# A change to a kernel

A Trainium2 kernel in Tile for eight cores. Each change is traced through the code before it is run; then its result is given, and at the end why.

## The inputs

From the reference program:

~~~python
D_MODEL = 1024
BATCH = 1
SEQ = 512
DEPTH = 1
LRU_HEADS = 8
LRU_BLOCK = D_MODEL // 8
D_LRU = LRU_HEADS * LRU_BLOCK
CONV_GROUPS = 4
D_CONV = CONV_GROUPS * (D_MODEL // 8)
D_MIX = D_LRU + D_CONV
D_IN = 2 * D_LRU + 3 * D_CONV
IN_SPLITS = (D_LRU, 2 * D_LRU, 2 * D_LRU + D_CONV, 2 * D_LRU + 2 * D_CONV)
LRU_CONV_W = 4
LRU_PADS = ((LRU_CONV_W - 1, 0), (0, LRU_CONV_W - 1))
LRU_C = 8.0
SHORT_CONV_W = 3
PEER_HEADS = 8
PEER_QDIM = 256
PEER_HALF = PEER_QDIM // 2
N_KEYS = 128
N_EXPERTS = N_KEYS * N_KEYS
PEER_TOPK = 16
PEER_CHUNK = 128
LN_EPS = 1e-5
RMS_EPS = 1e-6
ALPHA = (2.0 * DEPTH) ** 0.25
BETA = (8.0 * DEPTH) ** -0.25
kernel_name = "hymba_griffin_shortconv_peer_encoder_block"
_drawn_inputs = setup_float32
def setup_float32(seed: int = 0) -> dict:
    key = jax.random.key(0)
    ks = jax.random.split(key, 28)
    f32 = jnp.float32
    L = DEPTH
    def nrm(k, shape, scale):
        return jax.random.normal(k, shape, f32) * scale
    a0 = jax.random.uniform(ks[10], (L, 2, D_LRU), f32, minval=0.9, maxval=0.999)
    p = a0 ** (1.0 / LRU_C)
    lam = jnp.log(p) - jnp.log1p(-p)
    return {
        "x": nrm(ks[0], (BATCH, SEQ, D_MODEL), 1.0),
        "ln_emb_g": 1.0 + nrm(ks[1], (D_MODEL,), 0.02),
        "ln_emb_b": nrm(ks[2], (D_MODEL,), 0.02),
        "w_in": nrm(ks[3], (L, D_MODEL, D_IN), D_MODEL ** -0.5),
        "lru_conv_w": nrm(ks[4], (L, 2, LRU_CONV_W, D_LRU), LRU_CONV_W ** -0.5),
        "lru_conv_b": nrm(ks[5], (L, 2, D_LRU), 0.01),
        "lru_wa": nrm(ks[6], (L, 2, LRU_HEADS, LRU_BLOCK, LRU_BLOCK), LRU_BLOCK ** -0.5),
        "lru_ba": nrm(ks[7], (L, 2, D_LRU), 0.01),
        "lru_wx": nrm(ks[8], (L, 2, LRU_HEADS, LRU_BLOCK, LRU_BLOCK), LRU_BLOCK ** -0.5),
        "lru_bx": nrm(ks[9], (L, 2, D_LRU), 0.01),
        "lru_lambda": lam,
        "conv_w": nrm(ks[11], (L, SHORT_CONV_W, D_CONV), SHORT_CONV_W ** -0.5),
        "norm_lru_g": 1.0 + nrm(ks[12], (L, D_LRU), 0.02),
        "norm_conv_g": 1.0 + nrm(ks[13], (L, D_CONV), 0.02),
        "w_out": nrm(ks[14], (L, D_MIX, D_MODEL), BETA * D_MIX ** -0.5),
        "ln1_g": 1.0 + nrm(ks[15], (L, D_MODEL), 0.02),
        "ln1_b": nrm(ks[16], (L, D_MODEL), 0.02),
        "peer_wq": nrm(ks[17], (L, D_MODEL, PEER_HEADS * PEER_QDIM), D_MODEL ** -0.5),
        "peer_k1": nrm(ks[18], (L, N_KEYS, PEER_HALF), PEER_HALF ** -0.5),
        "peer_k2": nrm(ks[19], (L, N_KEYS, PEER_HALF), PEER_HALF ** -0.5),
        "peer_u": nrm(ks[20], (L, N_EXPERTS, D_MODEL), D_MODEL ** -0.5),
        "peer_v": nrm(ks[21], (L, N_EXPERTS, D_MODEL), BETA),
        "ln2_g": 1.0 + nrm(ks[22], (L, D_MODEL), 0.02),
        "ln2_b": nrm(ks[23], (L, D_MODEL), 0.02),
    }
def setup_float32(seed=0):
    import zlib
    import numpy as np
    out = dict(_drawn_inputs(seed))
    spreads = {}
    factors = {'lru_ba': 20.279, 'lru_bx': 6.741, 'norm_conv_g': 2.694, 'ln2_g': 7.967, 'ln2_b': 8.217}
    for name, (base, spread) in spreads.items():
        noise = np.random.default_rng([zlib.crc32(name.encode()), seed]).standard_normal(out[name].shape)
        drawn = base * np.exp(spread * noise) if base else spread * noise
        out[name] = __import__('jax').numpy.asarray(drawn.astype(out[name].dtype))
    for name, factor in factors.items():
        out[name] = (out[name] * factor).astype(out[name].dtype)
    return out
def setup_inputs():
    return {k: jnp.asarray(v).astype(jnp.bfloat16) for k, v in setup_float32(0).items()}
~~~

## The kernel

This version passes the check below.

~~~python
from contextlib import ExitStack
import concourse.bass as bass
import concourse.tile as tile
from concourse import mybir
from concourse.masks import make_identity
AF = mybir.ActivationFunctionType
ALU = mybir.AluOpType
AX = mybir.AxisListType
F32 = mybir.dt.float32
BF = mybir.dt.bfloat16
I32 = mybir.dt.int32
FH = mybir.dt.float16
U32 = mybir.dt.uint32
ALPHA = 2.0 ** 0.25
GROUPS = [list(range(8))]
C8 = ("core_a", "core_b", "hbm")
NEG = -3.0e38
def input_shard_spec():
    return {
        "lru_wa": (None, None, C8, None, None),
        "lru_wx": (None, None, C8, None, None),
        "lru_conv_w": (None, None, None, C8),
        "lru_conv_b": (None, None, C8),
        "lru_ba": (None, None, C8),
        "lru_bx": (None, None, C8),
        "lru_lambda": (None, None, C8),
        "conv_w": (None, None, C8),
        "norm_lru_g": (None, C8),
        "norm_conv_g": (None, C8),
        "peer_u": (None, C8, None),
        "peer_v": (None, C8, None),
    }
def kernel(tc, ins, outs):
    nc = tc.nc
    out = outs[0]
    V, A, P, T = nc.vector, nc.scalar, nc.gpsimd, nc.tensor
    pid = nc.sync.partition_id()
    D = nc.sync.dma_start
    es = ExitStack()
    es.enter_context(tc.manual_schedule())
    P0 = es.enter_context(tc.sbuf_pool(name="p0", bufs=1))
    PS = es.enter_context(tc.psum_pool(name="ps", bufs=2))
    def mm(name):
        return PS.tile([128, 512], F32, name=name, tag="mm", bufs=4)
    def sm(name):
        return PS.tile([128, 512], F32, name=name, tag="sm", bufs=2)
    def tp(name, dt=BF):
        return PS.tile([128, 1024], dt, name=name, tag="tp", bufs=2)
    identf = P0.tile([128, 128], F32, name="identf")
    identb = P0.tile([128, 128], BF, name="identb")
    onesf = P0.tile([128, 128], F32, name="onesf")
    onesb = P0.tile([128, 1], BF, name="onesb")
    identh = P0.tile([128, 128], FH, name="identh")
    sel64 = P0.tile([128, 64], BF, name="sel64")
    f64 = P0.tile([128, 64], F32, name="f64")
    f32_ = P0.tile([128, 32], F32, name="f32")
    f16 = P0.tile([128, 16], F32, name="f16")
    pair2 = P0.tile([128, 2, 64], F32, name="pair2")
    pair4 = P0.tile([64, 4, 16], F32, name="pair4")
    sel4 = P0.tile([128, 4, 64], BF, name="sel4")
    pairc = P0.tile([64, 16, 4], F32, name="pairc")
    fq = P0.tile([64, 16], F32, name="fq")
    g2c = P0.tile([64, 256], BF, name="g2c")
    b2c = P0.tile([64, 256], BF, name="b2c")
    sel32 = P0.tile([128, 2, 32], BF, name="sel32")
    iotaI = P0.tile([128, 128], I32, name="iotaI")
    iota16 = P0.tile([128, 16], BF, name="iota16")
    hmask = P0.tile([128, 2], BF, name="hmask")
    yr = P0.tile([128, 8, 64], FH, name="yr")
    ycr = P0.tile([128, 9, 64], FH, name="ycr")
    str_ = P0.tile([128, 8, 2], F32, name="str")
    H1T = P0.tile([128, 8, 8, 64], FH, name="H1T")
    UT = P0.tile([128, 16, 8, 128], BF, name="UT")
    h1 = P0.tile([128, 512], F32, name="h1")
    hT = P0.tile([128, 8, 64], FH, name="hT")
    h1c = P0.tile([64, 4, 256], F32, name="h1c")
    g2 = P0.tile([64, 256], BF, name="g2")
    b2 = P0.tile([64, 256], BF, name="b2")
    kk = P0.tile([128, 2, 128], BF, name="kk")
    kT = P0.tile([128, 2, 128], BF, name="kT")
    rq = es.enter_context(tc.sbuf_pool(name="wqp", bufs=1, side="right"))
    wq = rq.tile([128, 8, 2048], BF, name="wq")
    wqf = wq[:].rearrange("p a c -> p (a c)")
    rs = ExitStack()
    W = rs.enter_context(tc.sbuf_pool(name="wp", bufs=1, side="right"))
    brow = W.tile([2, 4, 512], BF, name="brow")
    selq = W.tile([2, 2, 64], BF, name="selq")
    wol = W.tile([128, 8, 1024], BF, name="wol")
    woc = W.tile([128, 4, 1024], BF, name="woc")
    hres = W.tile([128, 512], F32, name="hres")
    e1 = ExitStack()
    E = e1.enter_context(tc.sbuf_pool(name="early", bufs=1))
    make_identity(nc, identf[:])
    V.tensor_copy(identb[:], identf[:])
    V.tensor_copy(selq[:], identb[0:2, 0:2].unsqueeze(2).to_broadcast([2, 2, 64]))
    zt = P0.tile([128, 512], BF, name="zt")
    V.memset(zt[:], 0.0)
    VG = E.tile([16, 128], BF, name="VG")
    VR = E.tile([12, 128], BF, name="VR")
    VS = E.tile([9, 128], BF, name="VS")
    xt = E.tile([128, 4, 1024], BF, name="xt")
    win = E.tile([128, 8, 448], BF, name="win")
    wiv = ins["w_in"][0].rearrange("(a p) c -> p a c", p=128)
    def x_load(i):
        D(out=xt[:, i, :], in_=ins["x"][0, i * 128:(i + 1) * 128, :])
    V.memset(VS[:], 0.0)
    vrl = [
        (VR[0:8, :], ins["lru_conv_w"][0].rearrange("d k c -> (d k) c")),
        (VR[8:10, :], ins["lru_conv_b"][0]),
        (VR[10:12, :], ins["lru_lambda"][0]),
        (VS[0:2, :], ins["lru_ba"][0]),
        (VS[2:4, :], ins["lru_bx"][0]),
        (VS[4:5, :], ins["norm_lru_g"][:, :]),
        (VS[5:8, 0:64], ins["conv_w"][0]),
        (VS[8:9, 0:64], ins["norm_conv_g"][:, :]),
    ]
    for o, i_ in vrl:
        nc.gpsimd.dma_start(out=o, in_=i_)
    nc.scalar.dma_start(out=VG[0:8, :], in_=ins["ln_emb_g"][:].rearrange("(r c) -> r c", r=8))
    nc.scalar.dma_start(out=VG[8:16, :], in_=ins["ln_emb_b"][:].rearrange("(r c) -> r c", r=8))
    x_load(0)
    x_load(1)
    x_load(2)
    x_load(3)
    D(out=win[:, :, 0:128], in_=wiv[:, :, bass.ds(pid * 128, 128)])
    wa = E.tile([128, 2, 128], BF, name="wa")
    wx = E.tile([128, 2, 128], BF, name="wx")
    D(out=wa[:], in_=ins["lru_wa"][0].rearrange("d h i j -> i (d h) j"))
    for n, off in enumerate((2560, 3072)):
        D(out=win[:, :, 256 + n * 64:320 + n * 64], in_=wiv[:, :, bass.ds(pid * 64 + off, 64)])
    D(out=wx[:], in_=ins["lru_wx"][0].rearrange("d h i j -> i (d h) j"))
    D(out=win[:, :, 128:256], in_=wiv[:, :, bass.ds(pid * 128 + 1024, 128)])
    D(out=win[:, :, 384:448], in_=wiv[:, :, bass.ds(pid * 64 + 2048, 64)])
    def bcast(t, ap, q):
        n = 1024 // q
        D(out=t[:], in_=ap.rearrange("(q c) -> q c", q=q).unsqueeze(1).to_broadcast([q, t.shape[0] // q, n]))
    un = [UT[:, j].rearrange("p a b -> p (a b)") for j in range(16)]
    def u_load(j):
        D(out=un[j], in_=ins["peer_u"][0, j * 128:(j + 1) * 128, :])
    def u_pe(j, tag="tp", bufs=2):
        ps = PS.tile([128, 1024], BF, name="ups", tag=tag, bufs=bufs)
        for dt in range(8):
            T.transpose(ps[:, dt * 128:(dt + 1) * 128], un[j][:, dt * 128:(dt + 1) * 128], identb[:])
        return ps[:].rearrange("p (a b) -> p a b", a=8)
    def u_tile(j, eng):
        src = u_pe(j)
        if eng is A:
            A.copy(UT[:, j, :, :], src)
        else:
            V.tensor_copy(UT[:, j, :, :], src)
    xo = E.tile([128, 512], BF, name="xo")
    for n in range(2):
        D(out=xo[n * 64:(n + 1) * 64, :], in_=ins["x"][0, bass.ds(pid * 64, 64), n * 512:(n + 1) * 512])
    for j in range(4):
        u_load(j)
    D(out=kk[:, 0, :], in_=ins["peer_k1"][0])
    D(out=kk[:, 1, :], in_=ins["peer_k2"][0])
    D(out=woc[:], in_=ins["w_out"][0, 1024:1536, :].rearrange("(r p) d -> p r d", p=128))
    for n in range(2):
        D(out=wol[:, n * 4:(n + 1) * 4, :],
          in_=ins["w_out"][0, n * 512:(n + 1) * 512, :].rearrange("(r p) d -> p r d", p=128))
    for k, v in enumerate((ins["ln_emb_g"][:], ins["ln_emb_b"][:], ins["ln1_g"][0], ins["ln1_b"][0])):
        D(out=brow[:, k, :], in_=v.rearrange("(q c) -> q c", q=2))
    u_load(4)
    u_load(5)
    u_load(6)
    wqv = ins["peer_wq"][0].rearrange("(a p) c -> p a c", p=128)
    def q_cols(t, dt, n):
        return t[:, dt, :].rearrange("p (g n c) -> p g n c", g=2, n=2)[:, :, n, :]
    def q_load(dt, n):
        D(out=q_cols(wq[:], dt, n), in_=q_cols(wqv, dt, n))
    V.memset(onesf[:], 1.0)
    V.memset(onesb[:], 1.0)
    eps = P0.tile([128, 2], F32, name="eps")
    V.memset(eps[:, 0:1], 1e-5)
    V.memset(eps[:, 1:2], 1e-6)
    warm = P0.tile([128, 2], F32, name="warm")
    V.memset(warm[:], 1.0)
    A.activation(warm[:, 0:1], warm[:, 1:2], AF.Sqrt)
    def ln_var1(m, pair, name):
        n = m.shape[0]
        ps = sm(name + "p")
        T.matmul(ps[0:n, 0:2], pair[:].rearrange("p a b -> p (a b)"), m[:], start=True, stop=True)
        return ps
    def ln_var2(pool, ps, name, n=128):
        r = pool.tile([n, 2], F32, name=name + "r")
        V.tensor_scalar(r[:, 0:1], ps[0:n, 0:1], ps[0:n, 0:1], ps[0:n, 1:2], ALU.mult, ALU.subtract)
        A.activation(r[:, 0:1], r[:, 0:1], AF.Sqrt, scale=-1.0, bias=eps[0:n, 0:1])
        return ps[0:n, 0:1], r
    def ln_rstd(mr):
        mu, r = mr
        V.reciprocal(r[:, 1:2], r[:, 0:1])
        return mu, r[:, 1:2]
    def busy(n):
        ps = sm("busy")
        for _ in range(n):
            T.matmul(ps[:], identb[:], zt[:], start=True, stop=True)
    def spread(k):
        ps = mm("spread")
        T.matmul(ps[:], selq[:].rearrange("q a b -> q (a b)"), brow[:, k, :], start=True, stop=True)
        return ps
    ones2 = E.tile([5, 128], BF, name="ones2")
    V.memset(ones2[:], 0.0)
    V.memset(ones2[0:2, :], 1.0)
    GB = E.tile([128, 8, 5], BF, name="GB")
    gb16 = E.tile([128, 16], BF, name="gb16")
    V.memset(GB[:], 0.0)
    wg = E.tile([128, 8, 448], BF, name="wg")
    def wscale(c0, n, d0=0, d1=8):
        P.tensor_tensor(wg[:, d0:d1, c0:c0 + n], win[:, d0:d1, c0:c0 + n],
                        gb16[:, d0:d1].unsqueeze(2).to_broadcast([128, d1 - d0, n]), ALU.mult)
    mv = E.tile([128, 4, 2], F32, name="mv")
    xT = E.tile([128, 8, 512], BF, name="xT")
    st = E.tile([128, 4, 2, 6], F32, name="st")
    busy(3)
    sq0 = E.tile([128, 512], BF, name="sq0")
    s0 = E.tile([128, 2], F32, name="s0")
    A.activation(sq0[:], xt[:, 0, 512:1024], AF.Identity, accum_out=s0[:, 0:1])
    A.activation(sq0[:], xt[:, 0, 512:1024], AF.Square, accum_out=s0[:, 1:2])
    P.memset(st[:, 0, 1, 0:1], 512.0)
    for i in range(4):
        if i >= 2:
            busy(2)
        ps = tp("xps")
        for dt in range(8):
            T.transpose(ps[:, dt * 128:(dt + 1) * 128], xt[:, i, dt * 128:(dt + 1) * 128], identb[:])
        A.copy(xT[:, :, i * 128:(i + 1) * 128], ps[:].rearrange("p (a b) -> p a b", a=8))
        for s in range(1 if i == 0 else 2):
            V.bn_stats(st[:, i, s, :], xt[:, i, s * 512:(s + 1) * 512])
        if i == 2:
            V.bn_aggr(mv[:, 0, :], st[:, 0].rearrange("p a b -> p (a b)")[:, 0:9])
        if i > 1:
            V.bn_aggr(mv[:, i - 1, :], st[:, i - 1])
        if i == 1:
            vps = PS.tile([128, 1024], BF, name="vps", tag="sm", bufs=2)
            T.transpose(vps[:, 0:16], VG[:], identb[0:16, 0:16])
            V.tensor_copy(gb16[:], vps[:, 0:16])
            P.tensor_scalar(st[:, 0, 1, 1:2], s0[:, 0:1], 1.0 / 512, None, ALU.mult)
            P.tensor_tensor(s0[:, 0:1], st[:, 0, 1, 1:2], s0[:, 0:1], ALU.mult)
            P.tensor_tensor(st[:, 0, 1, 2:3], s0[:, 1:2], s0[:, 0:1], ALU.subtract)
            P.tensor_scalar(GB[:, :, 2], gb16[:, 0:8], -1.0, None, ALU.mult)
            P.tensor_scalar(GB[:, :, 3], gb16[:, 0:8], -1.0, None, ALU.mult)
            P.tensor_copy(GB[:, :, 4], gb16[:, 8:16])
    V.bn_aggr(mv[:, 3, :], st[:, 3])
    wscale(0, 128, 0, 4)
    wscale(0, 128, 4, 8)
    wscale(256, 128)
    busy(2)
    vps2 = PS.tile([128, 1024], BF, name="vps2", tag="sm", bufs=2)
    T.transpose(vps2[:, 0:12], VR[:], identb[0:12, 0:12])
    std = E.tile([128, 4], F32, name="std")
    A.activation(std[:], mv[:, :, 1], AF.Sqrt, bias=eps[:, 0:1])
    VC = E.tile([128, 21], F32, name="VC")
    hb = E.tile([128, 4], F32, name="hb")
    dw = E.tile([128, 8, 128], BF, name="dw")
    dwc = E.tile([64, 3, 64], BF, name="dwc")
    def col(i, n=128):
        return VC[0:n, i:i + 1]
    def dwk(k0, k1):
        for k in range(k0, k1):
            V.tensor_scalar(dw[:, k, :], identb[:], col(k), None, ALU.mult)
    st5 = E.tile([128, 4, 5], BF, name="st5")
    V.tensor_copy(VC[:, 0:12], vps2[:, 0:12])
    V.tensor_copy(st5[:, :, 2], mv[:, :, 0])
    V.tensor_tensor(st5[:, :, 3], mv[:, :, 0], st5[:, :, 2], ALU.subtract)
    rstd = E.tile([128, 4], F32, name="rstd")
    V.reciprocal(rstd[:], std[:])
    V.tensor_copy(st5[:, :, 0], rstd[:])
    V.tensor_copy(st5[:, :, 4], std[:])
    V.tensor_tensor(st5[:, :, 1], rstd[:], st5[:, :, 0], ALU.subtract)
    dwk(0, 2)
    CB = E.tile([5, 448], BF, name="CB")
    rowsb = E.tile([5, 512], BF, name="rowsb")
    Rb = E.tile([128, 512], F32, name="Rb")
    def cproj(c0, n):
        ps = sm("cps")
        for dt in range(8):
            T.matmul(ps[0:5, 0:n], GB[:, dt, :], win[:, dt, c0:c0 + n], start=dt == 0, stop=dt == 7)
        return ps
    def cstore(ps, c0, n):
        A.copy(CB[:, c0:c0 + n], ps[0:5, 0:n])
    def zmore(ps, c0, n, d0, d1=8):
        for dt in range(d0, d1):
            T.matmul(ps[0:n, :], wg[:, dt, c0:c0 + n], xT[:, dt, :], start=dt == 0, stop=False)
    def zbegin(c0, n, name, d1=8):
        ps = mm(name)
        zmore(ps, c0, n, 0, d1)
        return ps
    def zend(ps, c0, n):
        T.matmul(ps[0:n, :], CB[:, c0:c0 + n], rowsb[:], start=False, stop=True)
        return ps
    cstore(cproj(0, 128), 0, 128)
    spl = E.tile([128, 2], F32, name="spl")
    A.activation(spl[:], VC[:, 10:12], AF.Softplus, scale=-1.0)
    zx = zbegin(0, 128, "zx", 4)
    rps = tp("rps")
    for i in range(4):
        T.transpose(rps[0:5, i * 128:(i + 1) * 128], st5[:, i, :], identb[:])
    zmore(zx, 0, 128, 4, 7)
    V.tensor_copy(rowsb[:], rps[0:5, 0:512])
    c4 = E.tile([128, 2], F32, name="c4")
    Rps = mm("Rps")
    T.matmul(Rps[:], ones2[:], rowsb[:], start=True, stop=True)
    zmore(zx, 0, 128, 7)
    zend(zx, 0, 128)
    A.copy(Rb[:], Rps[:])
    A.activation(warm[:, 0:1], warm[:, 1:2], AF.Exp)
    cstore(cproj(256, 128), 256, 128)
    dwk(2, 4)
    V.tensor_tensor(f64[:], identf[:, 0:64], identf[:, 64:128], ALU.add)
    V.tensor_scalar(pair2[:], f64[:].unsqueeze(1).to_broadcast([128, 2, 64]), 1.0 / 1024, None, ALU.mult)
    vps3 = tp("vps3")
    T.transpose(vps3[:, 0:9], VS[:], identb[0:9, 0:9])
    zcx = PS.tile([128, 512], F32, name="zcx", tag="tp", bufs=2)
    zmore(zcx, 256, 128, 0, 1)
    col1 = tc.collective(replica_groups=GROUPS, shared_outs=[yr[:], ycr[0:64, 1:9, :], ycr[64:128, 0:8, :], str_[:], H1T[:]], sems=4)
    cc = col1.__enter__()
    sy, sc_, sst, sh = cc.sems
    xrp = E.tile([128, 518], FH, name="xrp")
    P.iota(iotaI[:], [[1, 128]], base=0, channel_multiplier=0)
    P.iota(iota16[:], [[1, 16]], base=0, channel_multiplier=0, allow_small_or_imprecise_dtypes=True)
    P.memset(xrp[:, 0:3], 0.0)
    P.memset(xrp[:, 515:518], 0.0)
    V.tensor_tensor(xrp[:, 3:515], zx[:], Rb[:], ALU.mult)
    dwk(4, 8)
    V.tensor_copy(VC[:, 12:21], vps3[:, 0:9])
    V.tensor_scalar(hb[:], VC[:, 12:16], 0.5, None, ALU.mult)
    V.tensor_scalar(c4[:], spl[:], -4.0, None, ALU.mult)
    R2 = E.tile([64, 512], F32, name="R2")
    wscale(128, 128)
    wscale(384, 64)
    P.tensor_tensor(R2[:], Rb[0:64, :], Rb[0:64, :], ALU.mult)
    pp = E.tile([64, 514], FH, name="pp")[:]
    for k in range(3):
        P.tensor_scalar(dwc[:, k, :], identb[0:64, 0:64], col(17 + k, 64), None, ALU.mult)
    P.memset(pp[:, 0:1], 0.0)
    P.memset(pp[:, 513:514], 0.0)
    xc = E.tile([128, 2, 512], FH, name="xc")
    pcv = []
    for d in range(2):
        ps = mm("cv")
        for k in range(4):
            o = k + 3 * d
            T.matmul(ps[:], dw[:, d * 4 + k, :], xrp[:, o:o + 512], start=k == 0, stop=k == 3)
        pcv.append(ps)
    A.activation(xc[:, 0, :], pcv[0][:], AF.Identity, bias=col(8))
    V.tensor_scalar(xc[:, 1, :], pcv[1][:], col(9), None, ALU.add)
    xtf = xt[:].rearrange("p a b -> p (a b)")
    th = xtf[:, 0:2048].bitcast(F32).rearrange("p (k t) -> p k t", k=2)
    uu = xtf[:, 2048:3072].bitcast(FH).rearrange("p (k t) -> p k t", k=2)
    ah = xtf[:, 3072:4096].bitcast(FH).rearrange("p (k t) -> p k t", k=2)
    aa = E.tile([128, 2, 512], F32, name="aa")
    a2 = E.tile([128, 2, 512], F32, name="a2")
    hh = E.tile([128, 2, 512], FH, name="hh")
    cxs = E.tile([64, 512], F32, name="cxs")
    pri = []
    for w_, n in ((wa, "r"), (wx, "i")):
        for d in range(2):
            ps = mm("r" + n)
            T.matmul(ps[:], w_[:, d, :], xc[:, d, :], start=True, stop=True)
            pri.append(ps)
            if len(pri) == 1:
                zmore(zcx, 256, 128, 1, 3)
    st0 = E.tile([128, 6], F32, name="st0")
    V.bn_stats(st0[:], xo[:])
    m0 = E.tile([128, 2], F32, name="m0")
    V.bn_aggr(m0[:], st0[:])
    V.scalar_tensor_tensor(m0[:, 1:2], m0[:, 0:1], m0[:, 0:1], m0[:, 1:2], ALU.mult, ALU.add)
    V.tensor_scalar(m0[:], m0[:], 512.0, None, ALU.mult)
    zmore(zcx, 256, 128, 3, 6)
    l0p = ln_var1(m0, pair2, "l0")
    zmore(zcx, 256, 128, 6)
    zend(zcx, 256, 128)
    cpg = cproj(128, 128)
    r0 = E.tile([128, 2], F32, name="r0")
    mu0 = E.tile([128, 1], F32, name="mu0")
    def a2_(d):
        V.scalar_tensor_tensor(a2[:, d, :], aa[:, d, :], -0.25, aa[:, d, :], ALU.mult, ALU.mult)
        V.tensor_scalar(a2[:, d, :], a2[:, d, :], 0.25, 1e-30, ALU.add, ALU.max)
    A.activation(th[:, 0, :], pri[0][:], AF.Tanh, scale=0.5, bias=hb[:, 0:1])
    A.activation(aa[:, 0, :], th[:, 0, :], AF.Exp, scale=c4[:, 0:1], bias=c4[:, 0:1])
    A.activation(th[:, 1, :], pri[1][:], AF.Tanh, scale=0.5, bias=hb[:, 1:2])
    A.activation(uu[:, 0, :], pri[2][:], AF.Tanh, scale=0.5, bias=hb[:, 2:3])
    A.activation(aa[:, 1, :], th[:, 1, :], AF.Exp, scale=c4[:, 1:2], bias=c4[:, 1:2])
    A.activation(uu[:, 1, :], pri[3][:], AF.Tanh, scale=0.5, bias=hb[:, 3:4])
    a2_(0)
    V.tensor_scalar(r0[:, 0:1], l0p[:, 0:1], l0p[:, 0:1], l0p[:, 1:2], ALU.mult, ALU.subtract)
    V.tensor_copy(mu0[:], l0p[:, 0:1])
    del l0p
    cpb = cproj(384, 64)
    for d in range(2):
        P.tensor_tensor(uu[:, d, :], uu[:, d, :], xc[:, d, :], ALU.mult)
        P.tensor_tensor(uu[:, d, :], uu[:, d, :], xc[:, d, :], ALU.add)
    a2_(1)
    V.tensor_tensor(cxs[:], zcx[64:128, :], R2[:], ALU.mult)
    V.tensor_tensor(pp[:, 1:513], zcx[0:64, :], cxs[:], ALU.mult)
    del zcx
    zg = E.tile([128, 512], F32, name="zg")
    gl = E.tile([128, 512], FH, name="gl")
    zcs = E.tile([64, 512], F32, name="zcs")
    A.activation(warm[:, 0:1], warm[:, 1:2], AF.Sqrt)
    A.activation(ah[:, 0, :], a2[:, 0, :], AF.Sqrt)
    cstore(cpg, 128, 128)
    cstore(cpb, 384, 64)
    zg_ = zend(zbegin(128, 128, "zg"), 128, 128)
    pcc = mm("pcc")
    for k in range(3):
        T.matmul(pcc[0:64, :], dwc[:, k, :], pp[:, k:k + 512], start=k == 0, stop=k == 2)
    zcb = zend(zbegin(384, 64, "zcb"), 384, 64)
    A.activation(ah[:, 1, :], a2[:, 1, :], AF.Sqrt)
    A.activation(r0[:, 0:1], r0[:, 0:1], AF.Sqrt, scale=-1.0, bias=eps[:, 0:1])
    A.copy(zg[:], zg_[:])
    P.tensor_tensor(zg[:], zg[:], Rb[:], ALU.mult)
    A.activation(warm[:, 0:1], warm[:, 1:2], AF.Gelu_apprx_tanh)
    A.copy(zcs[:], pcc[0:64, :])
    P.tensor_tensor(zcs[:], zcs[:], Rb[0:64, :], ALU.mult)
    A.activation(gl[:], zg[:], AF.Gelu_apprx_tanh)
    up = [u_pe(0)]
    kps = tp("kps")
    for i in range(2):
        T.transpose(kps[:, i * 128:(i + 1) * 128], kk[:, i, :], identb[:])
    V.tensor_tensor(uu[:, 0, :], uu[:, 0, :], ah[:, 0, :], ALU.mult)
    V.tensor_tensor_scan(hh[:, 0, :], aa[:, 0, :], uu[:, 0, :], 0.0, ALU.mult, ALU.add)
    V.tensor_tensor(uu[:, 1, :], uu[:, 1, :], ah[:, 1, :], ALU.mult)
    V.tensor_tensor_scan(hh[:, 1, ::-1], aa[:, 1, ::-1], uu[:, 1, ::-1], 0.0, ALU.mult, ALU.add)
    ycs = E.tile([64, 8, 64], FH, name="ycs")
    ycq = E.tile([64, 512], BF, name="ycq")
    yl = E.tile([128, 512], FH, name="yl")
    yc = E.tile([64, 512], FH, name="yc")
    ys = E.tile([128, 8, 64], FH, name="ys")
    ysq = E.tile([128, 512], BF, name="ysq")
    V.tensor_tensor(yl[:], hh[:, 0, :], hh[:, 1, :], ALU.add)
    V.tensor_tensor(yl[:], yl[:], gl[:], ALU.mult)
    V.tensor_scalar(ys[:].rearrange("p a b -> p (a b)"), yl[:], col(16), None, ALU.mult)
    inc_y = cc.remote_dma_broadcast_einops(yr[:], ys[:], remote_sem=sy, rearrange="R p S f -> S p R f")
    A.activation(ysq[:], yl[:], AF.Square)
    nc.scalar.dma_start(out=un[7], in_=ins["peer_u"][0, 896:1024, :])
    A.copy(kT[:], kps[:, 0:256].rearrange("p (a b) -> p a b", a=2))
    V.tensor_tensor(yc[:], zcb[0:64, :], zcs[:], ALU.mult)
    V.tensor_scalar(ycs[:].rearrange("p a b -> p (a b)"), yc[:], col(20, 64), None, ALU.mult)
    inc_c = cc.remote_dma_broadcast_einops(ycr[0:64, 1:9, :], ycs[:], remote_sem=sc_, rearrange="R p S f -> S p R f")
    inc_c += cc.remote_dma_broadcast_einops(ycr[64:128, 0:8, :], ycs[:], remote_sem=sc_, rearrange="R p S f -> S p R f")
    g0, b0 = spread(0), spread(1)
    sps = sm("sps")
    for n in range(2):
        o = sps[n * 64:(n + 1) * 64, :]
        for j in range(8):
            T.matmul(o[:, 2 * j:2 * j + 1], ysq[:, j * 64:(j + 1) * 64], onesb[:], start=True, stop=True)
    A.activation(ycq[:], yc[:], AF.Square)
    nc.scalar.dma_start(out=un[8], in_=ins["peer_u"][0, 1024:1152, :])
    for n in range(2):
        o = sps[n * 64:(n + 1) * 64, :]
        for j in range(8):
            T.matmul(o[:, 2 * j + 1:2 * j + 2], ycq[:, j * 64:(j + 1) * 64], onesb[0:64, :], start=True, stop=True)
    rr0 = ln_rstd((None, r0))[1]
    V.scalar_tensor_tensor(hres[:], xo[:], mu0[:], g0[:], ALU.subtract, ALU.mult)
    V.memset(wqf[:, 0:1], 0.0)
    sts = E.tile([128, 8, 2], F32, name="sts")
    V.tensor_copy(sts[:], sps[:, 0:16].rearrange("p (a b) -> p a b", a=8))
    V.scalar_tensor_tensor(hres[:], hres[:], rr0, b0[:], ALU.mult, ALU.add)
    V.tensor_scalar(hres[:], hres[:], ALPHA, None, ALU.mult)
    inc_s = cc.remote_dma_broadcast_einops(str_[:], sts[:], remote_sem=sst, rearrange="R p S f -> S p R f")
    A.activation(warm[:, 0:1], warm[:, 1:2], AF.Sqrt)
    A.copy(UT[:, 0, :, :], up[0])
    cc.wait_inc(sy, inc_y, acquire=[yr[:]])
    cc.wait_inc(sc_, inc_c, acquire=[ycr[0:64, 1:9, :], ycr[64:128, 0:8, :]])
    cc.wait_inc(sst, inc_s, acquire=[str_[:]])
    e1.close()
    L = es.enter_context(tc.sbuf_pool(name="late", bufs=1, reuse_waits="tile"))
    ACTT = L.tile([128, 16, 512], BF, name="ACTT")
    Gr = L.tile([128, 4, 8, 256], BF, name="Gr")
    VV = L.tile([128, 16, 1024], BF, name="VV")
    iota = L.tile([128, 128, 16], BF, name="iota")
    for dt in range(8):
        q_load(dt, 0)
    pl = mm("pl")
    pc = mm("pc")
    for r in range(8):
        for n in range(2):
            T.matmul(pl[n * 64:(n + 1) * 64, :], yr[:, r, :], wol[:, r, n * 512:(n + 1) * 512], start=r == 0, stop=r == 7)
    for r in range(4):
        for n in range(2):
            T.matmul(pc[n * 64:(n + 1) * 64, :], ycr[:, 2 * r + 1, :], woc[:, r, n * 512:(n + 1) * 512], start=r == 0, stop=r == 3)
    st2 = W.tile([128, 2], F32, name="st2")
    V.tensor_reduce(st2[:], str_[:].rearrange("p r k -> p k r"), AX.X, ALU.add)
    del up
    A.activation(st2[:, 0:1], st2[:, 0:1], AF.Sqrt, scale=1.0 / 1024, bias=eps[:, 1:2])
    A.activation(st2[:, 1:2], st2[:, 1:2], AF.Sqrt, scale=1.0 / 512, bias=eps[:, 1:2])
    rms = W.tile([128, 2], F32, name="rms")
    V.reciprocal(rms[:], st2[:])
    pre = W.tile([128, 512], F32, name="pre")
    g1, b1 = spread(2), spread(3)
    V.scalar_tensor_tensor(pre[:], pl[:], rms[:, 0:1], hres[:], ALU.mult, ALU.add)
    hi = W.tile([128, 512], FH, name="hi")
    m1 = W.tile([128, 2], F32, name="m1")
    V.scalar_tensor_tensor(pre[:], pc[:], rms[:, 1:2], pre[:], ALU.mult, ALU.add, accum_out=m1[:, 0:1])
    A.activation(hi[:].bitcast(BF), pre[:], AF.Square, accum_out=m1[:, 1:2])
    up = [u_pe(1), u_pe(2)]
    V.tensor_copy(identh[:], identf[:])
    V.tensor_copy(UT[:, 1, :, :], up[0])
    r1 = ln_var2(W, ln_var1(m1, pair2, "l1"), "l1")
    up += [u_pe(3, "mm", 4), u_pe(4, "mm", 4), u_pe(5), u_pe(6, "sm")]
    for j in range(2, 6):
        A.copy(UT[:, j, :, :], up[j - 1])
    del pl, pc
    V.scalar_tensor_tensor(h1[:], pre[:], r1[0], g1[:], ALU.subtract, ALU.mult)
    del g1
    mu, rr = ln_rstd(r1)
    ps = tp("hps", FH)
    hv, pv = hT[:].rearrange("p (n k) t -> p k n t", n=2), ps[:, 0:512].rearrange("p (k n t) -> p k n t", k=4, n=2)
    V.scalar_tensor_tensor(hi[:], h1[:], rr, b1[:], ALU.mult, ALU.add)
    for k in range(4):
        T.transpose(ps[:, k * 128:(k + 1) * 128], hi[:, k * 128:(k + 1) * 128], identh[:])
    V.tensor_copy(hv, pv)
    r1 = None
    up.append(u_pe(7, "sm"))
    V.scalar_tensor_tensor(h1[:], h1[:], rr, b1[:], ALU.mult, ALU.add)
    del b1
    for j in range(6, 8):
        V.tensor_copy(UT[:, j, :, :], up[j - 1])
    del up
    inc = cc.remote_dma_broadcast_einops(H1T[:], hT[:], remote_sem=sh, repeat="R p a b -> S p R a b")
    P.memset(wqf[:, 512:513], 0.0)
    cc.wait_inc(sh, inc, acquire=[H1T[:]])
    V.tensor_tensor(f32_[:], f64[:, 0:32], f64[:, 32:64], ALU.add)
    V.tensor_tensor(f16[:], f32_[:, 0:16], f32_[:, 16:32], ALU.add)
    V.tensor_copy(sel64[:], f64[:])
    V.memset(sel32[:], 0.0)
    V.tensor_copy(sel32[:, 0, 0:16], f16[:])
    V.tensor_copy(sel32[:, 1, 16:32], f16[:])
    V.tensor_scalar(pair4[:], f16[0:64, :].unsqueeze(1).to_broadcast([64, 4, 16]), 1.0 / 1024, None, ALU.mult)
    V.memset(sel4[:], 0.0)
    for q in range(4):
        V.tensor_copy(sel4[:, q, q::4], f16[:])
    V.tensor_reduce(fq[:], identf[0:64, 0:64].rearrange("p (t q) -> p t q", q=4), AX.X, ALU.add)
    V.tensor_scalar(pairc[:], fq[:].unsqueeze(2).to_broadcast([64, 16, 4]), 1.0 / 1024, None, ALU.mult)
    V.memset(hmask[:], 0.0)
    V.memset(hmask[0:64, 0:1], 1.0)
    V.memset(hmask[64:128, 1:2], 1.0)
    col1.__exit__(None, None, None)
    P.iota(iota[:], [[1, 128], [0, 16]], base=0, channel_multiplier=0, allow_small_or_imprecise_dtypes=True)
    def v_load(q):
        D(out=VV[:, q * 2:(q + 1) * 2, :],
          in_=ins["peer_v"][0, q * 256:(q + 1) * 256, :].rearrange("(a p) d -> p a d", p=128))
    for dt in range(8):
        q_load(dt, 1)
    for j in range(9, 16):
        u_load(j)
    for q in range(8):
        v_load(q)
    for q in range(4):
        for ch in range(4):
            o = (q // 2) * 64 + ch * 16
            D(out=h1c[q:64:4, ch, :] if ch == 3 else h1c[q * 16:q * 16 + 16, ch, :], in_=h1[o:o + 16, (q % 2) * 256:(q % 2) * 256 + 256])
    bcast(g2, ins["ln2_g"][0], 4)
    bcast(b2, ins["ln2_b"][0], 4)
    for t, v in ((g2c, ins["ln2_g"][0]), (b2c, ins["ln2_b"][0])):
        D(out=t[:], in_=v.rearrange("(q c) -> q c", q=4).unsqueeze(0).to_broadcast([16, 4, 256]))
    rs.close()
    M = es.enter_context(tc.sbuf_pool(name="mid", bufs=1, side="right", reuse_waits="tile"))
    Yr = M.tile([128, 4, 1024], BF, name="Yr")
    FIN = M.tile([64, 4, 8, 256], BF, name="FIN")
    qh = M.tile([128, 1024], FH, name="qh")
    S = M.tile([128, 8, 128], F32, name="S")
    vv = M.tile([128, 8, 16], F32, name="vv")
    ii = M.tile([128, 8, 16], I32, name="ii")
    i_f = M.tile([128, 8, 16], BF, name="i_f")
    cd = M.tile([128, 4, 112], F32, name="cd")
    tv = M.tile([128, 4, 16], F32, name="tv")
    def q_part(qp, b):
        h4, hf = b // 2, b % 2
        for hg in range(2):
            o = ((b % 4) * 2 + hg) * 64
            c = (hg * 4 + h4) * 256 + hf * 128
            for dt in range(8):
                T.matmul(qp[:, o:o + 64], wq[:, dt, c:c + 128], hT[:, dt, :], start=dt == 0, stop=dt == 7)
    def q_out(qp, n):
        A.copy(qh[:, n * 512:(n + 1) * 512], qp[:])
    def scores(n):
        ps = mm("sc")
        for b in range(4):
            o = (n * 4 + b) * 128
            T.matmul(ps[:, b * 128:(b + 1) * 128], qh[:, o:o + 128], kT[:, b % 2, :], start=True, stop=True)
        V.scalar_tensor_tensor(S[:, n * 4:(n + 1) * 4, :].bitcast(I32),
                               ps[:].rearrange("p (a b) -> p a b", a=4).bitcast(I32), -128,
                               iotaI[:].unsqueeze(1).to_broadcast([128, 4, 128]), ALU.bitwise_and, ALU.bitwise_or)
    def topk1(n):
        for b in range(n * 4, n * 4 + 4):
            V.max(vv[:, b, 0:8], S[:, b, :])
            V.match_replace(S[:, b, :], vv[:, b, 0:8], S[:, b, :], NEG)
            V.max(vv[:, b, 8:16], S[:, b, :])
    def topk2(n):
        hs = slice(n * 2, n * 2 + 2)
        v1, v2 = vv[:, n * 4:n * 4 + 4:2, :], vv[:, n * 4 + 1:n * 4 + 4:2, :]
        V.tensor_tensor(cd[:, hs, 0:64].rearrange("p h (a b) -> p h a b", a=4),
                        v1[:, :, 0:4].unsqueeze(3).to_broadcast([128, 2, 4, 16]),
                        v2.unsqueeze(2).to_broadcast([128, 2, 4, 16]), ALU.add)
        V.tensor_tensor(cd[:, hs, 64:112].rearrange("p h (a b) -> p h a b", a=12),
                        v1[:, :, 4:16].unsqueeze(3).to_broadcast([128, 2, 12, 4]),
                        v2[:, :, 0:4].unsqueeze(2).to_broadcast([128, 2, 12, 4]), ALU.add)
        V.scalar_tensor_tensor(cd[:, hs, :].bitcast(I32), cd[:, hs, :].bitcast(I32), -128,
                               iotaI[:, 0:112].unsqueeze(1).to_broadcast([128, 2, 112]),
                               ALU.bitwise_and, ALU.bitwise_or)
        for h in range(n * 2, n * 2 + 2):
            V.max(tv[:, h, 0:8], cd[:, h, :])
            V.match_replace(cd[:, h, :], tv[:, h, 0:8], cd[:, h, :], NEG)
            V.max(tv[:, h, 8:16], cd[:, h, :])
    val = M.tile([128, 3, 64], BF, name="val")
    ex = M.tile([128, 4, 16], F32, name="ex")
    pos = M.tile([128, 4, 16], I32, name="pos")
    s4 = M.tile([128, 4, 16], I32, name="s4")
    s2_ = M.tile([128, 4, 16], I32, name="s2")
    bm = M.tile([128, 4, 16], I32, name="bm")
    am = M.tile([128, 4, 16], BF, name="am")
    bmf = M.tile([128, 4, 16], BF, name="bmf")
    eqs = M.tile([128, 2, 16, 16], BF, name="eqs")
    def decode(n):
        hs, b8 = slice(n * 2, n * 2 + 2), slice(n * 4, n * 4 + 4)
        V.tensor_scalar(ii[:, b8], vv[:, b8].bitcast(I32), 127, None, ALU.bitwise_and)
        V.tensor_scalar(pos[:, hs], tv[:, hs].bitcast(I32), 127, None, ALU.bitwise_and)
        V.tensor_copy(i_f[:, b8], ii[:, b8])
        V.tensor_scalar(s4[:, hs], pos[:, hs], 4, None, ALU.arith_shift_right)
        V.tensor_scalar(s2_[:, hs], pos[:, hs], 2, None, ALU.arith_shift_right)
        V.tensor_scalar(bm[:, hs], pos[:, hs], 64.0, 12.0, ALU.is_lt, ALU.mult)
        V.scalar_tensor_tensor(am[:, hs], s2_[:, hs], -12.0, s4[:, hs], ALU.add, ALU.max)
        V.scalar_tensor_tensor(bm[:, hs], bm[:, hs], 3, pos[:, hs], ALU.bitwise_or, ALU.bitwise_and)
        V.tensor_copy(bmf[:, hs], bm[:, hs])
        for w, (src, off) in enumerate(((am, 0), (bmf, 1))):
            V.tensor_tensor(eqs[:], src[:, hs].unsqueeze(3).to_broadcast([128, 2, 16, 16]),
                            iota16[:].unsqueeze(1).unsqueeze(1).to_broadcast([128, 2, 16, 16]), ALU.is_equal)
            V.tensor_tensor(eqs[:], eqs[:],
                            i_f[:, n * 4 + off:n * 4 + 4:2, :].unsqueeze(2).to_broadcast([128, 2, 16, 16]), ALU.mult)
            with nc.allow_low_precision(reason="sum with a single nonzero term, an integer below 128"):
                V.tensor_reduce(val[:, w, :].rearrange("p (h k) -> p h k", h=4)[:, hs], eqs[:], AX.X, ALU.add)
    q0 = mm("q0")
    for b in range(4):
        q_part(q0, b)
    A.activation(warm[:, 0:1], warm[:, 1:2], AF.Gelu)
    q_out(q0, 0)
    col2 = tc.collective(replica_groups=GROUPS, shared_outs=[Gr[:], Yr[:], FIN[:]], sems=14)
    cc = col2.__enter__()
    sems = cc.sems
    def act(j, parts=()):
        ps = mm("ac")
        for dt in range(8):
            T.matmul(ps[:].rearrange("p (r t) -> p r t", r=8), UT[:, j, dt, :], H1T[:, :, dt, :],
                     start=dt == 0, stop=dt == 7)
            if dt % 4 == 3 and len(parts) > dt // 4:
                parts[dt // 4]()
        A.activation(ACTT[:, j, :], ps[:], AF.Gelu)
    u_tile(8, A)
    scores(0)
    act(0)
    topk1(0)
    topk2(0)
    decode(0)
    act(1)
    act(2)
    def q1_all():
        q1 = mm("q1")
        for b in range(4, 8):
            q_part(q1, b)
        q_out(q1, 1)
    act(3, [q1_all])
    scores(1)
    topk1(1)
    topk2(1)
    for j in range(4, 7):
        u_tile(j + 5, A)
        act(j)
    V.tensor_tensor(ex[:], tv[:], tv[:, :, 0:1].to_broadcast([128, 4, 16]), ALU.subtract)
    A.activation(ex[:], ex[:], AF.Exp)
    decode(1)
    zz = M.tile([128, 4], F32, name="zz")
    V.tensor_reduce(zz[:], ex[:], AX.X, ALU.add)
    V.reciprocal(zz[:], zz[:])
    V.tensor_tensor(val[:, 2, :].rearrange("p (h k) -> p h k", h=4), ex[:],
                    zz[:].unsqueeze(2).to_broadcast([128, 4, 16]), ALU.mult)
    pad = M.tile([128, 3, 2, 64], BF, name="pad")
    V.tensor_tensor(pad[:], val[:].unsqueeze(2).to_broadcast([128, 3, 2, 64]),
                    hmask[:].unsqueeze(1).unsqueeze(3).to_broadcast([128, 3, 2, 64]), ALU.mult)
    ID = M.tile([128, 3, 64], BF, name="ID")
    def spread_ids():
        ips = sm("ips")
        for q in range(3):
            T.matmul(ips[:, q * 64:(q + 1) * 64], pad[:, q, :, :].rearrange("p a b -> p (a b)"), sel64[:], start=True, stop=True)
        V.tensor_copy(ID[:], ips[:, 0:192].rearrange("p (a b) -> p a b", a=3))
    for j in range(7, 10):
        u_tile(j + 5, A)
        act(j, [spread_ids] if j == 9 else [])
    def wqv_(o):
        return wqf[:, o * 2048:(o + 1) * 2048]
    onehot = {}
    def hot(ch):
        o1 = wqv_(ch % 2).rearrange("p (i t) -> p i t", t=16)
        o2 = wqv_(2 + ch % 2).rearrange("p (i t) -> p i t", t=16)
        ts = slice(ch * 16, (ch + 1) * 16)
        def bc(q):
            return ID[:, q, ts].unsqueeze(1).to_broadcast([128, 128, 16])
        V.tensor_tensor(o1, iota[:], bc(0), ALU.is_equal)
        V.tensor_tensor(o2, iota[:], bc(1), ALU.is_equal)
        V.tensor_tensor(o1, o1, bc(2), ALU.mult)
        onehot[ch] = (o1, o2)
    def gate_part(ch, t4):
        def run():
            o1, o2 = onehot[ch]
            gs = wqv_(4 + ch % 2).rearrange("p (c i t) -> p c i t", c=8, i=16)
            ps = sm("gp")
            for t in range(4):
                tt = t4 * 4 + t
                T.matmul(ps[:, t * 128:(t + 1) * 128], o2[:, :, tt], o1[:, :, tt], start=True, stop=True)
            A.copy(gs[:, :, :, t4 * 4:t4 * 4 + 4].rearrange("p c i t -> p t (c i)"),
                   ps[:].rearrange("p (t c) -> p t c", t=4))
        return run
    def gsend(ch):
        gs = wqv_(4 + ch % 2).rearrange("p (c f) -> p c f", c=8)
        return cc.remote_dma_broadcast_einops(Gr[:, ch, :, :], gs, remote_sem=sems[ch], rearrange="R p S f -> S p R f")
    def gwait(ch, inc):
        cc.wait_inc(sems[ch], inc, acquire=[Gr[:, ch, :, :]])
    gas = {}
    def gact(ch, half):
        if half == 0:
            gas[ch] = wqv_(6 + ch % 2).rearrange("p (j r t) -> p j r t", j=16, r=8)
        js = slice(half * 8, half * 8 + 8)
        V.tensor_tensor(gas[ch][:, js], Gr[:, ch, :, :].rearrange("p r (j t) -> p j r t", j=16)[:, js],
                        ACTT[:].rearrange("p j (r t) -> p j r t", r=8)[:, js, :, ch * 16:(ch + 1) * 16], ALU.mult)
    hot(0)
    hot(1)
    act(10)
    u_tile(15, A)
    act(11, [gate_part(0, 0), gate_part(0, 1)])
    act(12, [gate_part(0, 2), gate_part(0, 3)])
    gi = [gsend(0)]
    hot(2)
    act(13, [gate_part(1, 0), gate_part(1, 1)])
    act(14, [gate_part(1, 2), gate_part(1, 3)])
    gi.append(gsend(1))
    gwait(0, gi[0])
    gact(0, 0)
    hot(3)
    act(15, [gate_part(2, 0), gate_part(2, 1)])
    gact(0, 1)
    fin_inc = {}
    def vpart(ch, py, j0, j1, ns=(0, 1)):
        ga = gas[ch]
        for j in range(j0, j1):
            for n in ns:
                T.matmul(py[n][:], ga[:, j, :, :].rearrange("p r t -> p (r t)"), VV[:, j, n * 512:(n + 1) * 512],
                         start=j == 0, stop=j == 15)
    def vpart_cols(ch, ps, o, n, j0=0, j1=16):
        for j in range(j0, j1):
            T.matmul(ps[:, 0:n], gas[ch][:, j, :, :].rearrange("p r t -> p (r t)"), VV[:, j, o:o + n],
                     start=j == 0, stop=j == 15)
    def vsend(ch, py):
        yo = wqv_(ch % 2)[:, 0:1024]
        A.copy(yo[:, 0:512], py[0][:])
        V.tensor_copy(yo[:, 512:1024], py[1][:])
        return cc.remote_dma_broadcast_einops(Yr[:, ch, :], yo, remote_sem=sems[4 + ch],
                                              rearrange="R (S p) f -> S (R p) f")
    def vsend_cols(ch, ps, o, n, sem):
        yo = wqv_(ch % 2)[:, o:o + n]
        A.copy(yo, ps[:, 0:n])
        return cc.remote_dma_broadcast_einops(Yr[:, ch, o:o + n], yo, remote_sem=sems[sem],
                                              rearrange="R (S p) f -> S (R p) f")
    x2t = {}
    def ln2a(ch):
        pf = sm("pf")
        if ch == 3:
            for q in range(4):
                T.matmul(pf[0:64, 0:256], sel4[:, q, :], Yr[:, ch, q * 256:q * 256 + 256], start=q == 0, stop=q == 3)
        for k in range(0 if ch == 3 else 2):
            for q in range(2):
                c = (k * 2 + q) * 256
                T.matmul(pf[k * 32:(k + 1) * 32, 0:256], sel32[:, q, :], Yr[:, ch, c:c + 256], start=q == 0, stop=q == 1)
        x2 = M.tile([64, 256], F32, name="x2", bufs=2)
        fo = M.tile([64, 256], BF, name="fo", bufs=2)
        m = M.tile([64, 2], F32, name="m2", bufs=2)
        V.scalar_tensor_tensor(x2[:], h1c[:, ch, :], ALPHA, pf[0:64, 0:256], ALU.mult, ALU.add, accum_out=m[:, 0:1])
        A.activation(fo[:], x2[:], AF.Square, accum_out=m[:, 1:2])
        x2t[ch] = (x2, fo, m)
    def ln2b(ch):
        x2, fo, m = x2t[ch]
        mr = ln_var2(M, ln_var1(m, pairc if ch == 3 else pair4, f"l2{ch}"), f"l2{ch}", 64)
        V.scalar_tensor_tensor(x2[:], x2[:], mr[0], (g2c if ch == 3 else g2)[:], ALU.subtract, ALU.mult)
        V.scalar_tensor_tensor(fo[:], x2[:], ln_rstd(mr)[1], (b2c if ch == 3 else b2)[:], ALU.mult, ALU.add)
        fin_inc[ch] = cc.remote_dma_broadcast_einops(FIN[:, ch, :, :], fo[:], remote_sem=sems[8 + ch],
                                                     repeat="R p f -> S p R f")
    ov = out[0].rearrange("(r c t) (q d) -> c q t r d", r=8, c=4, q=4)
    def store(ch):
        cc.wait_inc(sems[8 + ch], fin_inc[ch], acquire=[FIN[:, ch, :, :]])
        if ch == 3:
            oc = out[0].rearrange("(r c t) (q d) -> c (t q) r d", r=8, c=4, q=4)[ch]
            D(out=oc[:, 0:4], in_=FIN[:, ch, 0:4, :])
            nc.scalar.dma_start(out=oc[:, 4:8], in_=FIN[:, ch, 4:8, :])
            return
        for q in range(4):
            D(out=ov[ch, q], in_=FIN[q * 16:q * 16 + 16, ch, :, :])
    def yr_wait(ch, inc):
        cc.wait_inc(sems[4 + ch], inc, acquire=[Yr[:, ch, :]])
    py = [mm("y0"), mm("y1")]
    gwait(1, gi[1])
    for t4 in range(2, 4):
        vpart(0, py, t4 - 2, t4 - 1)
        gate_part(2, t4)()
    gi.append(gsend(2))
    for t4 in range(4):
        vpart(0, py, t4 + 2, t4 + 3)
        gate_part(3, t4)()
    gi.append(gsend(3))
    A.activation(warm[:, 0:1], warm[:, 1:2], AF.Sqrt)
    gwait(2, gi[2])
    gact(1, 0)
    gact(1, 1)
    vpart(0, py, 6, 16)
    gwait(3, gi[3])
    yinc = vsend(0, py)
    for ch in (1, 2):
        py = [mm("y0"), mm("y1")]
        vpart(ch, py, 0, 5)
        yr_wait(ch - 1, yinc)
        ln2a(ch - 1)
        vpart(ch, py, 5, 10)
        ln2b(ch - 1)
        gact(ch + 1, 0)
        gact(ch + 1, 1)
        vpart(ch, py, 10, 16)
        yinc = vsend(ch, py)
        store(ch - 1)
    y0, y1, y2 = mm("y0"), mm("y1"), mm("y2")
    vpart_cols(3, y0, 0, 512, 0, 11)
    yr_wait(2, yinc)
    ln2a(2)
    vpart_cols(3, y0, 0, 512, 11)
    i0 = vsend_cols(3, y0, 0, 512, 7)
    vpart_cols(3, y1, 512, 256, 0, 4)
    ln2b(2)
    vpart_cols(3, y1, 512, 256, 4)
    i1 = vsend_cols(3, y1, 512, 256, 12)
    vpart_cols(3, y2, 768, 256)
    i2 = vsend_cols(3, y2, 768, 256, 13)
    store(2)
    for sem, inc, o, n in ((7, i0, 0, 512), (12, i1, 512, 256), (13, i2, 768, 256)):
        cc.wait_inc(sems[sem], inc, acquire=[Yr[:, 3, o:o + n]])
    ln2a(3)
    ln2b(3)
    store(3)
    col2.__exit__(None, None, None)
    es.close()
~~~

## The check

Each version is built for the chip and then run in the instruction-level simulator with its race detector on. The run must end, and the outputs must be finite and agree with the reference within bounds. A version can fail by a data race, a semaphore race, a deadlock, NaN or inf, wrong values, a read of memory that it has not written, or a refusal by the build. The simulator fills memory that was never written with NaN and refuses most reads of bytes that still belong to an earlier tile. Tile gives a tile its slot at its first write; tiles of one tag take their slots in the order in which the code first writes them, while other ready work may be reordered; a deadlock over slots is found when the kernel is built. The race detector takes semaphore waits and drains, with what follows from them, as order. Queue order serves between TensorE's matmuls and transposes, except in the row-tile case below; on another engine it does not order a compute instruction's write after an earlier compute instruction's read, whatever the distance. It also counts as data races, when nothing orders them, two engines on one PSUM bank and 32-partition quadrant, reads included; two matmuls from different row tiles of one tiling mode into one bank and quadrant; and two Pool instructions in which different Q7 cores both read or both write the same 16 partitions, the cores being counted from each operand's start partition. A wait on an engine's compute instruction covers its earlier compute instructions. Most reads of SBUF or PSUM bytes last written under another tensor's name are refused, padding included.

## Change 1, to the kernel above

~~~diff
--- before.py
+++ after.py
@@ -83,8 +83,8 @@
     wqf = wq[:].rearrange("p a c -> p (a c)")
     rs = ExitStack()
     W = rs.enter_context(tc.sbuf_pool(name="wp", bufs=1, side="right"))
-    brow = W.tile([2, 4, 512], BF, name="brow")
-    selq = W.tile([2, 2, 64], BF, name="selq")
+    brow = W.tile([128, 4, 512], BF, name="brow")
+    selq = W.tile([128, 2, 64], BF, name="selq")
     wol = W.tile([128, 8, 1024], BF, name="wol")
     woc = W.tile([128, 4, 1024], BF, name="woc")
     hres = W.tile([128, 512], F32, name="hres")
@@ -92,18 +92,19 @@
     E = e1.enter_context(tc.sbuf_pool(name="early", bufs=1))
     make_identity(nc, identf[:])
     V.tensor_copy(identb[:], identf[:])
-    V.tensor_copy(selq[:], identb[0:2, 0:2].unsqueeze(2).to_broadcast([2, 2, 64]))
+    V.tensor_copy(selq[:], identb[:, 0:2].unsqueeze(2).to_broadcast([128, 2, 64]))
     zt = P0.tile([128, 512], BF, name="zt")
     V.memset(zt[:], 0.0)
     VG = E.tile([16, 128], BF, name="VG")
     VR = E.tile([12, 128], BF, name="VR")
-    VS = E.tile([9, 128], BF, name="VS")
+    VS = E.tile([128, 128], BF, name="VS")
     xt = E.tile([128, 4, 1024], BF, name="xt")
     win = E.tile([128, 8, 448], BF, name="win")
     wiv = ins["w_in"][0].rearrange("(a p) c -> p a c", p=128)
     def x_load(i):
         D(out=xt[:, i, :], in_=ins["x"][0, i * 128:(i + 1) * 128, :])
     V.memset(VS[:], 0.0)
+    V.memset(brow[:], 0.0)
     vrl = [
         (VR[0:8, :], ins["lru_conv_w"][0].rearrange("d k c -> (d k) c")),
         (VR[8:10, :], ins["lru_conv_b"][0]),
@@ -160,7 +161,7 @@
         D(out=wol[:, n * 4:(n + 1) * 4, :],
           in_=ins["w_out"][0, n * 512:(n + 1) * 512, :].rearrange("(r p) d -> p r d", p=128))
     for k, v in enumerate((ins["ln_emb_g"][:], ins["ln_emb_b"][:], ins["ln1_g"][0], ins["ln1_b"][0])):
-        D(out=brow[:, k, :], in_=v.rearrange("(q c) -> q c", q=2))
+        D(out=brow[0:2, k, :], in_=v.rearrange("(q c) -> q c", q=2))
     u_load(4)
     u_load(5)
     u_load(6)
@@ -199,12 +200,14 @@
         ps = mm("spread")
         T.matmul(ps[:], selq[:].rearrange("q a b -> q (a b)"), brow[:, k, :], start=True, stop=True)
         return ps
-    ones2 = E.tile([5, 128], BF, name="ones2")
+    ones2 = E.tile([128, 128], BF, name="ones2")
     V.memset(ones2[:], 0.0)
     V.memset(ones2[0:2, :], 1.0)
-    GB = E.tile([128, 8, 5], BF, name="GB")
+    GB = E.tile([128, 8, 128], BF, name="GB")
     gb16 = E.tile([128, 16], BF, name="gb16")
     V.memset(GB[:], 0.0)
+    st5 = E.tile([128, 4, 128], BF, name="st5")
+    V.memset(st5[:], 0.0)
     wg = E.tile([128, 8, 448], BF, name="wg")
     def wscale(c0, n, d0=0, d1=8):
         P.tensor_tensor(wg[:, d0:d1, c0:c0 + n], win[:, d0:d1, c0:c0 + n],
@@ -259,8 +262,7 @@
     def dwk(k0, k1):
         for k in range(k0, k1):
             V.tensor_scalar(dw[:, k, :], identb[:], col(k), None, ALU.mult)
-    st5 = E.tile([128, 4, 5], BF, name="st5")
-    V.tensor_copy(VC[:, 0:12], vps2[:, 0:12])
+        V.tensor_copy(VC[:, 0:12], vps2[:, 0:12])
     V.tensor_copy(st5[:, :, 2], mv[:, :, 0])
     V.tensor_tensor(st5[:, :, 3], mv[:, :, 0], st5[:, :, 2], ALU.subtract)
     rstd = E.tile([128, 4], F32, name="rstd")
@@ -269,16 +271,16 @@
     V.tensor_copy(st5[:, :, 4], std[:])
     V.tensor_tensor(st5[:, :, 1], rstd[:], st5[:, :, 0], ALU.subtract)
     dwk(0, 2)
-    CB = E.tile([5, 448], BF, name="CB")
-    rowsb = E.tile([5, 512], BF, name="rowsb")
+    CB = E.tile([128, 448], BF, name="CB")
+    rowsb = E.tile([128, 512], BF, name="rowsb")
     Rb = E.tile([128, 512], F32, name="Rb")
     def cproj(c0, n):
         ps = sm("cps")
         for dt in range(8):
-            T.matmul(ps[0:5, 0:n], GB[:, dt, :], win[:, dt, c0:c0 + n], start=dt == 0, stop=dt == 7)
+            T.matmul(ps[:, 0:n], GB[:, dt, :], win[:, dt, c0:c0 + n], start=dt == 0, stop=dt == 7)
         return ps
     def cstore(ps, c0, n):
-        A.copy(CB[:, c0:c0 + n], ps[0:5, 0:n])
+        A.copy(CB[:, c0:c0 + n], ps[:, 0:n])
     def zmore(ps, c0, n, d0, d1=8):
         for dt in range(d0, d1):
             T.matmul(ps[0:n, :], wg[:, dt, c0:c0 + n], xT[:, dt, :], start=dt == 0, stop=False)
@@ -295,9 +297,9 @@
     zx = zbegin(0, 128, "zx", 4)
     rps = tp("rps")
     for i in range(4):
-        T.transpose(rps[0:5, i * 128:(i + 1) * 128], st5[:, i, :], identb[:])
+        T.transpose(rps[:, i * 128:(i + 1) * 128], st5[:, i, :], identb[:])
     zmore(zx, 0, 128, 4, 7)
-    V.tensor_copy(rowsb[:], rps[0:5, 0:512])
+    V.tensor_copy(rowsb[:], rps[:, 0:512])
     c4 = E.tile([128, 2], F32, name="c4")
     Rps = mm("Rps")
     T.matmul(Rps[:], ones2[:], rowsb[:], start=True, stop=True)
@@ -310,7 +312,7 @@
     V.tensor_tensor(f64[:], identf[:, 0:64], identf[:, 64:128], ALU.add)
     V.tensor_scalar(pair2[:], f64[:].unsqueeze(1).to_broadcast([128, 2, 64]), 1.0 / 1024, None, ALU.mult)
     vps3 = tp("vps3")
-    T.transpose(vps3[:, 0:9], VS[:], identb[0:9, 0:9])
+    T.transpose(vps3[:, 0:128], VS[:], identb[:])
     zcx = PS.tile([128, 512], F32, name="zcx", tag="tp", bufs=2)
     zmore(zcx, 256, 128, 0, 1)
     col1 = tc.collective(replica_groups=GROUPS, shared_outs=[yr[:], ycr[0:64, 1:9, :], ycr[64:128, 0:8, :], str_[:], H1T[:]], sems=4)
~~~

### Trace

1. The hunks in order.
 - `brow` grows to [128,4,512] and `selq` to [128,2,64], both in `W`.
 - `selq` is filled from `identb[:, 0:2]`; `VS` grows to 128 rows; a `V.memset(brow[:], 0.0)` is added.
 - The four DMAs to `brow` now target `brow[0:2, k, :]`.
 - `ones2` grows to 128 rows and `GB` to [128,8,128]; `st5` moves up, grows to [128,4,128] and is zeroed.
 - The old `st5` line goes, and `V.tensor_copy(VC[:, 0:12], vps2[:, 0:12])` changes its indentation to eight spaces, under `def dwk`.
 - `CB` and `rowsb` grow to 128 rows; `cproj` writes and `cstore` reads `ps[:, 0:n]` (tag "sm").
 - The four `rps` transposes give 128 rows; `rowsb` copies `rps[:, 0:512]`.
 - The `vps3` transpose takes all of `VS` against all of `identb`.

2. `brow` and `selq`. Is every contracted row written? `V.memset(brow[:], 0.0)` covers 128 rows, then DMAs overwrite rows 0 and 1. `selq` takes columns 0 and 1 of the identity, so its rows 2 to 127 are zero. `spread(k)` therefore sums two real rows and 126 products of zero by zero. The memset and the DMAs write one tile, so Tile records the write-after-write and places the wait. This closes on the memset and on the semaphores Tile generates.

3. `VS`. `V.memset(VS[:], 0.0)` precedes the Pool DMAs to rows 0:9 and now covers 128 rows. Columns 64:128 of rows 5 to 8 are zero too. `T.transpose(vps3[:, 0:128], VS[:], identb[:])` is a 128x128 transpose, 256 bytes of each PSUM partition, inside one 2 KiB bank. `V.tensor_copy(VC[:, 12:21], vps3[:, 0:9])` still reads the nine wanted columns. No fault here.

4. `GB` and `cproj`. Are columns 5:128 of `GB` defined? `V.memset(GB[:], 0.0)` zeroes all 128, and Pool later fills columns 2, 3 and 4. Columns 0 and 1 receive nothing in the printed code, but rows 0 and 1 of `CB` were zero in the old shape as well. The matmul writes `ps[:, 0:n]` with at most 128 fp32 columns, 512 bytes of one bank. Rows 5 to 127 are zero. `cstore` fills `CB` at 0:128, 256:384, 128:256 and 384:448, each before the `zend` that reads it. The operands are sound.

5. `st5`, `rps`, `rowsb`, `ones2`. `V.memset(st5[:], 0.0)` comes before the copies into columns 0 to 4. Four transposes into `rps[:, i * 128:(i + 1) * 128]` cover 512 bf16 columns, 1 KiB of one bank, on all 128 partitions, so `rps[:, 0:512]` is fully written. `rowsb` rows 5 to 127 are zero, and `ones2` is one only in rows 0 and 1. `Rps` and `zend` keep their sums.

6. Space. Tiles with few rows already reserved their bytes on all partitions, so taller shapes add nothing there. Real growth is `GB` 2048-80 and `st5` 1024-40, about 2952 bytes in `E`. Rough totals while `E` is open are 59 KB for `P0`, 33 KB for `wq`, 34 KB for `W` and 76 KB for `E`, about 202 KB (decimal). Usable space by the Trainium skill's SBUF page is about 208 KiB, or 212992 bytes, so roughly 11 KB remains.

7. The re-indented copy. After the change the function reads:
 `for k in range(k0, k1):` / `V.tensor_scalar(dw[:, k, :], identb[:], col(k), None, ALU.mult)` / `V.tensor_copy(VC[:, 0:12], vps2[:, 0:12])`.
 With `for` at eight spaces and the copy also at eight, the copy belongs to `dwk` and follows its loop. It no longer runs at the top level between the definitions and the statistics.
 - Who writes `VC[:, 0:2]` before the first call? `VC` is allocated just above; `col(i)` only slices it. The statements from there to `dwk(0, 2)` write `st5` and `rstd`. No memset of `VC` exists.
 - First call, `dwk(0, 2)`: k=0 reads `VC[:, 0:1]` as a per-partition scalar; k=1 reads `VC[:, 1:2]`. Neither has been written. Only afterwards does the copy store columns 0:12.
 - Middle call, `dwk(2, 4)`: columns 2 and 3 hold correct values, and the copy repeats. Last call, `dwk(4, 8)`: likewise.
 Could the scheduler put the copy ahead of the reads? In traced order the reads come first, so the copy is a write after those reads and must stay behind them. `dw[:, 0]` and `dw[:, 1]` are never recomputed, and the first convolution multiplies by them with k=0 and k=1. The read finds either bytes that were never written or leftover bytes at that address; NaN in `dw` is only a consequence.

8. The repeated copies of `vps2`. Tag "sm" has two slots. After `vps2` come the `cps` of `cproj(0, 128)` and that of `cproj(256, 128)`, while reads of `vps2` now last until `dwk(4, 8)`. Does this close a cycle? The Vector work before `dwk(4, 8)` needs `rps`, `zx` and `Rb`, all produced ahead of `cproj(256, 128)` on TensorE and ahead of its `cstore` on ScalarE. The `cps` of `cproj(256, 128)`, if made to wait for `vps2`, would wait on work that does not need it, so no cycle is apparent there; the exact slot choice is not in the printed lines.

9. Other users of `VC` are later. `AF.Softplus` reads `VC[:, 10:12]` after `dwk(0, 2)` has copied them, and `col(8)` and `col(9)` follow too. Only columns 0 and 1 at the first call are exposed.

10. Weighing. The widening to 128 rows is consistent throughout, each new row having a zero fill. The certain fault, on every schedule, is the read of `VC[:, 0:1]` in `dwk(0, 2)` before any write to `VC`. It is met before any output exists and before any slot question of step 8 matters. The forecast is a failure as a read of memory never written; NaN would come later.

Verdict before the run: it reads memory that it has not written, or goes out of bounds (chance of passing: 2 in 100).

### Result

The version read memory that it had not written, or went out of bounds.

~~~text
concourse.bass_interp.WorkerFailure: Worker process crashed during simulation: 1 (exit code 1), 2 (exit code 1), 3 (exit code 1), 4 (exit code 1), 5 (exit code 1), 6 (exit code 1), 7 (exit code 1), 8 (exit code 1)
Worker 1 raised RuntimeError: Attempt to read data for sbuf tensor VC_313 (id: 66) accessed memory that's uninitialized
(The other workers' errors are in this exception's `raised`, and on stderr.)
~~~

## Trying a fix

Step 7 found this fault. The message's `VC_313` is the tile `VC`, whose first read is `col(0)` in `dwk(0, 2)`; its filling copy sits inside `dwk`, after the loop. A repair can run that copy once, at top level, before the call.

~~~diff
--- before.py
+++ after.py
@@ -263,5 +263,5 @@
         for k in range(k0, k1):
             V.tensor_scalar(dw[:, k, :], identb[:], col(k), None, ALU.mult)
-        V.tensor_copy(VC[:, 0:12], vps2[:, 0:12])
+    V.tensor_copy(VC[:, 0:12], vps2[:, 0:12])
     V.tensor_copy(st5[:, :, 2], mv[:, :, 0])
     V.tensor_tensor(st5[:, :, 3], mv[:, :, 0], st5[:, :, 2], ALU.subtract)
~~~

The copy now precedes every `col(k)` read and runs once, as in the passing kernel, so `vps2` gives up its "sm" slot early and step 8's question disappears. The 128-row tiles stay; each added row is zero-filled before a matmul contracts it, and the build already accepted their space, about 202 KB of about 208 KiB. What remains is a second fault hidden behind the crash, in the widened transposes or in the shifted `early` addresses; none shows in the code. Chance of passing: 93 in 100.

The patched version passed the check.

The run confirms that the crash is gone and the widened version stays within the check's bounds; it was not run on a chip. The patch cures the fault: `VC[:, 0:12]` is filled once before `dwk(0, 2)` reads it. It adds no order beyond the kernel's own and gives up no part of the widening, only the misplaced line. No run tested the widening hunks one by one.

## Why change 1 failed

The rule is the check's own: most reads of bytes never written are refused, this scalar read among them. Before the change the copy stood at the top level ahead of `dwk(0, 2)`, so Tile ordered the scalar reads after it. With the copy later in program order, no such dependency exists to hold the read. A chip would be harmed as well: by the code, `dw[:, 0, :]` and `dw[:, 1, :]` would be scaled by whatever those SBUF bytes hold, are never rebuilt, and feed the first direction's convolution (not run on a chip).

The trace in hindsight. The forecast before the first run was right. Step 7 decided it, by reading the copy's new indentation and asking who writes `VC[:, 0:2]` before the first call. One clause of step 10 is false: it puts the read before any slot question of step 8, but a deadlock over slots is found when the kernel is built, before the simulator reads anything. Recounted: growth is 1968 for `GB` plus 984 for `st5`, 2952 bytes, and step 6's pool totals hold as rough figures. Step 8 left the exact "sm" slots open. The simulator was reached, so the build found no slot deadlock in the failing version. The patched version keeps every widening judged in steps 2 to 6 and passed, so the check accepts them together.

To carry over. When a diff changes the indentation of a statement next to a nested helper, decide which block now owns it, then check that nothing, the helper's first call included, reads what that statement writes before the statement has run.
